# A change to a kernel

A Trainium2 kernel in Tile. Each change is traced through the code before it is run; then its result is given, and at the end why.

## The inputs

From the reference program:

~~~python
D_MODEL = 1024
BATCH = 1
SEQ = 512
DEPTH = 1
CTX_LEN = 256
GRID_W = 64
EPS = 1e-6
CHUNK = 128
A_GROUPS = 8
A_WIDTH = 1024
A_GROUP_DIM = A_WIDTH // A_GROUPS
N_HEADS = 16
N_KV_HEADS = 4
HEAD_DIM = 64
B_WIDTH = N_HEADS * HEAD_DIM
KV_WIDTH = N_KV_HEADS * HEAD_DIM
WINDOW = 128
BLOCK = 128
ROPE_BASE = 10000.0
N_EXPERTS = 16
CAPACITY_FACTOR = 2
D_EXPERT = 2048
OFF_U = 0
OFF_VA = OFF_U + A_WIDTH
OFF_Q = OFF_VA + A_WIDTH
OFF_K = OFF_Q + B_WIDTH
OFF_VB = OFF_K + KV_WIDTH
OFF_GATE = OFF_VB + KV_WIDTH
IN_COLS = OFF_GATE + 2 * D_MODEL
kernel_name = "hybrid_gmlp_window_gqa_ec_moe_dit"
_drawn_inputs = setup_inputs
def setup_inputs(seed: int = 0) -> dict:
    key = jax.random.key(seed)
    ks = jax.random.split(key, 24)
    f32 = jnp.float32
    D = D_MODEL
    def nrm(k, shape, s):
        return jax.random.normal(k, shape, f32) * s
    return {
        "x": nrm(ks[0], (BATCH, SEQ, D), 1.0),
        "c": nrm(ks[1], (BATCH, D), 1.0),
        "ctx": nrm(ks[2], (BATCH, CTX_LEN, D), 1.0),
        "c_ctx": nrm(ks[3], (D,), 1.0),
        "w_ada": nrm(ks[4], (DEPTH, D, 6 * D), 0.3 * D ** -0.5),
        "b_ada": nrm(ks[5], (DEPTH, 6 * D), 0.02),
        "norm1_g": 1.0 + nrm(ks[6], (DEPTH, D), 0.05),
        "w_in": nrm(ks[7], (DEPTH, D, IN_COLS), D ** -0.5),
        "b_merge_gate": nrm(ks[8], (DEPTH, 2 * D), 0.02),
        "gmlp_ln_g": 1.0 + nrm(ks[9], (DEPTH, A_WIDTH), 0.05),
        "gmlp_ln_b": nrm(ks[10], (DEPTH, A_WIDTH), 0.02),
        "w_spatial": nrm(ks[11], (DEPTH, A_GROUPS, CHUNK, CHUNK), CHUNK ** -0.5),
        "b_spatial": nrm(ks[12], (DEPTH, A_GROUPS, CHUNK), 0.02),
        "attn_sink": nrm(ks[13], (DEPTH, N_HEADS), 0.5),
        "w_proj_a": nrm(ks[14], (DEPTH, A_WIDTH, D), A_WIDTH ** -0.5),
        "w_proj_b": nrm(ks[15], (DEPTH, B_WIDTH, D), B_WIDTH ** -0.5),
        "w_out": nrm(ks[16], (DEPTH, D, D), D ** -0.5),
        "norm2_g": 1.0 + nrm(ks[17], (DEPTH, D), 0.05),
        "w_router": nrm(ks[18], (DEPTH, D, N_EXPERTS), D ** -0.5),
        "w_exp_gate": nrm(ks[19], (DEPTH, N_EXPERTS, D, D_EXPERT), D ** -0.5),
        "w_exp_up": nrm(ks[20], (DEPTH, N_EXPERTS, D, D_EXPERT), D ** -0.5),
        "w_exp_down": nrm(ks[21], (DEPTH, N_EXPERTS, D_EXPERT, D), D_EXPERT ** -0.5),
        "final_g": 1.0 + nrm(ks[22], (D,), 0.05),
    }
def setup_inputs(seed=0):
    import zlib
    import numpy as np
    out = dict(_drawn_inputs(seed))
    spreads = {}
    factors = {'ctx': 8.0,
     'c_ctx': 6.148,
     'b_ada': 5.619,
     'norm1_g': 8.0,
     'b_merge_gate': 8.0,
     'gmlp_ln_g': 8.0,
     'gmlp_ln_b': 8.0,
     'b_spatial': 8.0,
     'attn_sink': 8.0,
     'w_proj_b': 3.535,
     'norm2_g': 8.0}
    for name, (base, spread) in spreads.items():
        noise = np.random.default_rng([zlib.crc32(name.encode()), seed]).standard_normal(out[name].shape)
        drawn = base * np.exp(spread * noise) if base else spread * noise
        out[name] = __import__('jax').numpy.asarray(drawn.astype(out[name].dtype))
    for name, factor in factors.items():
        out[name] = (out[name] * factor).astype(out[name].dtype)
    return out
~~~

## The kernel

This version passes the check below. Parts that the changes do not touch are left out, as marked.

~~~python
import numpy as np
import concourse.bass as bass
import concourse.tile as tile
from concourse import mybir
F32 = mybir.dt.float32
F32R = mybir.dt.float32r
AF = mybir.ActivationFunctionType
ALU = mybir.AluOpType
AX = mybir.AxisListType
PSUM = bass.MemoryType.PSUM
P = 128
D = 1024
T = 512
NT = 4
CT = 2
KD = 8
H = 16
G = 4
DH = 64
E = 16
CAP = 64
DE = 2048
EPS = 1e-6
NEG = -1e30
NS = 26
KEEP = 24
PARTS = (0, 9, 11, 15, 24)
SLOTS = (
# ... lines 29 to 37 left out
TAB_MASK = 0
TAB_C = 1152
TAB_S = 1408
TAB_IOTA = 1664
TAB_ID = 1728
TAB_N = 1856
C_BADA = 0
C_N1 = 16
C_C = 24
C_CCTX = 32
C_BG = 40
C_N2 = 56
C_LG = 64
C_LB = 72
C_FG = 80
C_N = 88
C_FIRST = 40
def shape_tables():
# ... lines 56 to 71 left out
    iota = np.tile(np.arange(1, CAP + 1, dtype=np.float32), (P, 1))
    return np.concatenate([mask.reshape(P, -1), cos.reshape(P, -1), sin.reshape(P, -1),
                           iota, np.eye(P, dtype=np.float32)], axis=1).astype(np.float32)
def bc_rows(ap1d, n):
    return bass.AP(tensor=ap1d.tensor, offset=ap1d.offset, ap=[[0, P], [1, n]])
def layer(tc, I, out, dbg=None):
# ... lines 78 to 80 left out
    with ExitStack() as st:
        cp = st.enter_context(tc.tile_pool(name="cp", bufs=1))
        sm = st.enter_context(tc.tile_pool(name="sm", bufs=6))
        tiny = st.enter_context(tc.tile_pool(name="tiny", bufs=12))
        psb = st.enter_context(tc.tile_pool(name="psb", bufs=4, space=PSUM))
        ps2 = st.enter_context(tc.tile_pool(name="ps2", bufs=2, space=PSUM))
        st.enter_context(tc.manual_schedule())
        homes = iter(SLOTS)
        slots = ExitStack()
        slot_pools = {i: (slots if i < KEEP else st).enter_context(tc.tile_pool(name=f"slot{i}", bufs=1))
                      for i in (*range(KEEP, NS), *range(KEEP))}
        def W(dt=F32):
            return slot_pools[next(homes)].tile([P, 2048], dt, name="w")
        def S(dt=F32):
            return sm.tile([P, 512], dt, name="s")
        def V(n=4):
            t = tiny.tile([P, 16], F32, name="v")
            return t[:, :n]
        def B(dt=F32):
            return psb.tile([P, 512], dt, name="b")
        def B2():
            return ps2.tile([P, 1024], F32, name="b2")
        def split(hi, lo, raw, eng=dve):
            act.activation(hi, raw, AF.Copy)
            eng.tensor_tensor(lo, raw, hi.bitcast(F32), ALU.subtract)
        def mm3(o, sh, sl, mh, ml, first, last):
            pe.matmul(o, sh, mh, start=first, stop=False)
            pe.matmul(o, sh, ml, start=False, stop=False)
            pe.matmul(o, sl, mh, start=False, stop=last)
        tab = W()
        tab2 = cp.tile([P, TAB_N - TAB_IOTA], F32, name="tab2")
# ... lines 112 to 117 left out
        idr = cp.tile([P, P], F32R, name="idr")
        dve.tensor_copy(idr, idt)
        mhalf = cp.tile([P, 1], F32, name="mhalf")
# ... lines 121 to 123 left out
        silu_c = cp.tile([P, KD], F32, name="silu_c")
        vT = cp.tile([P, C_N], F32, name="vT")
        modT = cp.tile([P, 16, 2], F32, name="modT")
        sink = cp.tile([P, H], F32, name="sink")
# ... lines 128 to 149 left out
        def load(i):
            if i >= len(chunks) or i in raws:
                return
            r = W()
# ... lines 154 to 167 left out
        def prep(i, piece=None):
            if i >= len(chunks) or i in split_done and i not in partial:
                return
            load(i)
            by_row = lambda w: w.rearrange("p (k c) -> p k c", c=512 if i < 2 or i >= 30 else 256)
            if i not in split_done:
                split_done[i] = (by_row(W(F32R)), by_row(W(F32R)))
                partial[i] = 0
            hi, lo = split_done[i]
            k0 = partial[i]
            k1 = hi.shape[1] if piece is None else k0 + hi.shape[1] // 4
            split(hi[:, k0:k1], lo[:, k0:k1], by_row(raws[i])[:, k0:k1], dve if piece is None else gp)
            partial[i] = k1
            if k1 == hi.shape[1]:
                del partial[i]
        partial = {}
        tiles = {}
        def prep_tile(i):
            c, f = divmod(i, 2)
            if c >= 30 or i in tiles:
                return
            load(c)
            hl_ = W(F32R)
            rv = raws[c].rearrange("p (k c) -> p k c", k=KD)[:, :, f * P:(f + 1) * P]
            hi, lo = [hl_[:, x * D:(x + 1) * D].rearrange("p (k c) -> p k c", k=KD) for x in range(2)]
            split(hi, lo, rv)
            tiles[i] = (hi, lo)
        xs = [W(), W()]
# ... lines 196 to 204 left out
        def load_ada(h):
            for i in range(4):
                w = W()
                for j in range(2):
                    k = 2 * i + j
                    wv = w[:, j * D:(j + 1) * D].rearrange("p (m c) -> p m c", m=2)
                    src = I["w_ada"][0, k * P:(k + 1) * P, 0:2048].rearrange("p (m a c) -> a p m c", m=2, a=2)[h]
                    sp.dma_start(wv, src)
                ada[h, i] = w
# ... lines 214 to 221 left out
        sp.dma_start(rows2[C_LB - C_FIRST:C_LB - C_FIRST + 8, :], I["gmlp_ln_b"][0].rearrange("(r p) -> r p", p=P))
        sp.dma_start(rows2[C_FG - C_FIRST:C_FG - C_FIRST + 8, :], I["final_g"].rearrange("(r p) -> r p", p=P))
        def rstd_of(ss, n):
            m = V(1)
            dve.tensor_scalar(m, ss, 1.0 / n, EPS, ALU.mult, ALU.add)
            r = V(1)
            gp.tensor_tensor(r, m, mhalf, ALU.pow)
            return r
        def sum_sq(xt):
            scr = B2()
            ss = V(1)
            act.activation(scr, xt, AF.Square, accum_out=ss)
            return ss
        def scale_rows(xt, ss):
            r = rstd_of(ss, D)
            dve.tensor_scalar(xt, xt, r, None, ALU.mult)
# ... lines 238 to 244 left out
        def mod_rows(h, i):
            if i == 0:
                pms[h] = b2m[:, :512] if h else B()
            for m in range(2):
                for j in range(2):
                    o = 32 * (2 * j + m)
                    pe.matmul(pms[h][o:o + 32, :], sT[:, 2 * i + j, :], ada[h, i][:, j * D + m * 512:j * D + (m + 1) * 512],
                              start=(i == 0), stop=(i == 3))
        def mod_cols(h, fill=lambda: None):
# ... lines 254 to 261 left out
            mv = modT.rearrange("p (m q) c -> p m q c", m=2)[:, :, 4 * h:4 * h + 4]
            bv = vT[:, C_BADA:C_BADA + 16].rearrange("p (m q) -> p m q", m=2)[:, :, 4 * h:4 * h + 4]
            for c in range(2):
                dve.tensor_tensor(mv[:, :, :, c], ptv[:, 0, :, :, c], bv, ALU.add)
                dve.tensor_tensor(mv[:, :, :, c], ptv[:, 1, :, :, c], mv[:, :, :, c], ALU.add)
            for c in range(2):
                dve.scalar_tensor_tensor(mv[:, 1, :, c], mv[:, 1, :, c], 1.0,
                                         vT[:, C_N1 + 4 * h:C_N1 + 4 * h + 4], ALU.add, ALU.mult)
        def mod_x(h, preps=0):
            for k in range(4 * h, 4 * h + 5):
                if k < 4 * h + 4:
                    dve.tensor_scalar(hr(k), hr(k), modT[:, 8 + k, 0:1], modT[:, k, 0:1], ALU.mult, ALU.add)
                    act.activation(hh(k), hr(k), AF.Copy)
                    if k % 4 < preps:
                        prep(0, 0)
                if k > 4 * h:
                    dve.tensor_tensor(hl(k - 1), hr(k - 1), hh(k - 1).bitcast(F32), ALU.subtract)
        cr, chi, clo = W(), W(F32R), W(F32R)
        def mod_ctx(h):
            for k in range(4 * h, 4 * h + 4):
                c = slice(k * 256, (k + 1) * 256)
                dve.tensor_scalar(cr[:, c], cr[:, c], modT[:, 8 + k, 1:2], modT[:, k, 1:2], ALU.mult, ALU.add)
            c = slice(h * D, (h + 1) * D)
            split(chi[:, c], clo[:, c], cr[:, c])
        K2 = [W(F32R) for _ in range(3)]
        Vs = W()
        vv = Vs[:, :6 * 256].rearrange("p (t g d) -> p t g d", t=6, g=G)
        def rope(o, src, t, nh, eng=dve):
# ... lines 290 to 297 left out
            for b in range(2):
                sb_ = sinT[:, t, :, b, :][:, None].to_broadcast([P, nh, 2, 16])
                dve.tensor_tensor(tv[:, :, :, b, :], sv[:, :, :, 1 - b, :], sb_, ALU.mult)
            eng.tensor_tensor(o, o, tmp[:, :n], ALU.add)
        KS = {}
        def stack_keys(kt, src):
            kh, kl = S(F32R), S(F32R)
            KS[kt] = (kh, kl)
            khv = kh[:, :512].rearrange("p (g x d) -> p g x d", g=G, x=2)
            klv = kl[:, :512].rearrange("p (g x d) -> p g x d", g=G, x=2)
            sb_ = src.rearrange("p (g d) -> p g d", g=G)[:, :, None, :].to_broadcast([P, G, 2, DH])
            act.activation(khv, sb_, AF.Copy, scale=0.125)
            for x in range(2):
                dve.scalar_tensor_tensor(klv[:, :, x, :], src.rearrange("p (g d) -> p g d", g=G), 0.125,
                                         khv[:, :, x, :].bitcast(F32), ALU.mult, ALU.subtract)
        def turn_keys(kt):
            for x, kk in enumerate(KS.pop(kt)):
                p = B(F32R)
                for g in range(G):
                    pe.transpose(p[:, g * P:(g + 1) * P], kk[:, g * P:(g + 1) * P], idr)
                if kt < 2:
                    d = K2[2].rearrange("p (x g j q) -> p x g j q", x=2, g=G, j=2)[:, x, :, kt, :]
                else:
                    d = K2[x].rearrange("p (g j q) -> p g j q", g=G, j=NT)[:, :, kt - 2, :]
                act.activation(d, p.bitcast(F32).rearrange("p (g q) -> p g q", g=G), AF.Copy)
        def turn_rows():
            p = B2()
            n = C_N - C_FIRST
            pe.transpose(p[:, :n], rows2, idt[:n, :n])
            dve.tensor_copy(vT[:, C_FIRST:], p[:, :n])
        def turn_ctx():
            for i in range(4):
                p = B2()[:, :512]
                for j in range(2):
                    for t in range(CT):
                        k = 2 * i + j
                        pe.transpose(p[:, (2 * j + t) * P:(2 * j + t + 1) * P],
                                     xc[:, t * D + k * P:t * D + (k + 1) * P], idt)
                if i % 2:
                    act.activation(cr[:, i * 512:(i + 1) * 512], p, AF.Copy)
                else:
                    dve.tensor_copy(cr[:, i * 512:(i + 1) * 512], p)
# ... lines 340 to 344 left out
        for t in range(NT + 1):
            if t < NT:
                x_r[t] = rstd_of(x_ss[t], D)
            if t == NT - 1:
                dve.tensor_copy(vT[:, :C_FIRST], pv[:, :C_FIRST])
            if t:
                dve.tensor_scalar(xt_(t - 1), xt_(t - 1), x_r[t - 1], None, ALU.mult)
        act.activation(silu_c, vT[:, C_C:C_C + 8], AF.Silu)
        act.activation(sT[:, :, 0:1], silu_c[:, :, None], AF.Copy)
        act.activation(sT[:, :, 1:2], vT[:, C_CCTX:C_CCTX + 8, None], AF.Silu)
        for k in range(KD):
            p = B()
# ... lines 357 to 378 left out
        def project(kt, k):
            wh, wl = split_done[k // 4]
            if kt < 2:
                c0 = k * 256 + kt * P
                a, b = chi[:, c0:c0 + P], clo[:, c0:c0 + P]
            else:
                a, b = hh(k)[:, (kt - 2) * P:(kt - 1) * P], hl(k)[:, (kt - 2) * P:(kt - 1) * P]
            mm3(kp(kt), a, b, wh[:, k % 4, :], wl[:, k % 4, :], k == 0, k == KD - 1)
# ... lines 387 to 402 left out
        todo = [0, 1, 2, 3]
        mod_cols(1, lambda: [project(0, todo.pop(0)) for _ in range(2)])
        mod_x(1)
        kps[1] = B2()
# ... lines 407 to 412 left out
        def key_tile(kt):
            act.activation(vv[:, kt], kp(kt)[:, 256:].rearrange("p (g d) -> p g d", g=G), AF.Copy)
            if kt < 2:
                stack_keys(kt, kp(kt)[:, :256])
            else:
                kr = S()
                rope(kr[:, :256], kp(kt)[:, :256], kt - 2, G)
                stack_keys(kt, kr[:, :256])
# ... lines 421 to 428 left out
        QT = {}
        def project_tiles(ci, evict, ahead):
            for t in range(NT):
                wh, wl = split_done[ci]
                p = B()
                for k in range(KD):
                    mm3(p[:, :256], hh(k)[:, t * P:(t + 1) * P], hl(k)[:, t * P:(t + 1) * P],
                        wh[:, k, :], wl[:, k, :], k == 0, k == KD - 1)
                    if k % 2:
                        if stages:
                            stages.pop(0)()
                        if k == 1:
                            ahead(t)
# ... lines 442 to 456 left out
                def parts():
                    act.activation(q2v[:, :, 0, :], qrv, AF.Copy)
                    eng.tensor_tensor(q2v[:, :, 1, :], qrv, q2v[:, :, 0, :].bitcast(F32), ALU.subtract)
                def turn():
                    pt_ = B(F32R)
                    for h in range(4):
                        pe.transpose(pt_[:, h * P:(h + 1) * P], q2[:, h * P:(h + 1) * P], idr)
                    act.activation(qv[:, :, t * P:(t + 1) * P],
                                   pt_.bitcast(F32).rearrange("p (h t) -> p h t", h=4), AF.Copy)
                return [lambda: rope(qr[:, :256], p[:, :256], t, 4, eng), parts, lambda: None, turn]
            return project_tiles(ci, evict, lambda t: prep(ci + 1, t))
        VA = []
# ... lines 469 to 472 left out
            def evict(t, p):
                d = VA[t // 2][:, (t % 2) * D + c * 256:(t % 2) * D + (c + 1) * 256]
                return [lambda: act.activation(d, p[:, :256], AF.Copy)]
            def ahead(t):
                if c < 3:
                    prep(ci + 1, t)
                elif t in (0, 2):
                    prep_tile(20 + t // 2)
            return project_tiles(ci, evict, ahead)
        yb = []
        SMX = {}
        lg_slots = [W() for _ in range(3)]
        lg_bufs = [lg_slots[i // 3][:, (i % 3) * 644:(i % 3 + 1) * 644] for i in range(8)]
        def attn_scores(g, n):
# ... lines 487 to 492 left out
            for r in range(4):
# ... lines 494 to 504 left out
                dve.tensor_tensor_reduce(s[:, :w_], p[:, 256:256 + w_], mask[:, c0:c0 + w_],
                                         -1.0, sk, ALU.add, ALU.min, mx[:, r:r + 1])
                sm_t.append(s)
                yield
        def attn_exp(g, n):
            sm_t, mx, kts = SMX[g, n]
            w_ = len(kts) * P + 1
            den = V(4)
            SMX[g, n] += (den,)
            for r in range(4):
                act.activation(sm_t[r][:, :w_], sm_t[r][:, :w_], AF.Exp, bias=mx[:, r:r + 1], scale=-1.0,
                               accum_out=den[:, r:r + 1])
                yield
        def attn_norm(g, n):
            sm_t, mx, kts, den = SMX[g, n]
            w_ = len(kts) * P
            for r in range(4):
                if r % 2 == 0:
                    rd = V(2)
                    dve.reciprocal(rd, den[:, r:r + 2])
                if r == 3:
                    act.activation(sm_t[r][:, :w_], sm_t[r][:, :w_], AF.Copy, scale=rd[:, 1:2])
                else:
                    dve.tensor_scalar(sm_t[r][:, :w_], sm_t[r][:, :w_], rd[:, r % 2:r % 2 + 1], None, ALU.mult)
                yield
        def attn_out(g, blk):
            sm_t, mx, kts, den = SMX.pop((g, blk))
            if g % 2 == 0 and blk == 0:
                yb.append(W())
            y = B()
            ss = {}
            def weigh(j):
                s = ss.pop(j)
                for h in range(2):
                    pe.matmul(y[h * 64:(h + 1) * 64, :256], vv[:, kts[j], g, :], s[:, h * 256:(h + 1) * 256],
                              start=(j == 0), stop=(j == len(kts) - 1))
# ... lines 541 to 559 left out
        def filler():
            for g in range(1, G):
                yield from q_chunk(g)
            for c in range(4):
                yield from va_chunk(c)
# ... lines 565 to 597 left out
        while stages:
            stages.pop(0)()
        wsp, wst = W(), None
        wsr = wsp[:, :D].rearrange("p (g q) -> p g q", g=8)
# ... lines 602 to 613 left out
        def fold_bias():
            for a in range(2):
                p = B()
                pe.matmul(p, ones, wsT[:, a * 4:a * 4 + 4, :], start=True, stop=True)
                for g in range(a * 4, a * 4 + 4):
                    dve.scalar_tensor_tensor(bsp[:, g, :], p[:, g % 4 * P:(g % 4 + 1) * P], vT[:, C_LB + g:C_LB + g + 1],
                                             bsp[:, g, :], ALU.mult, ALU.add)
        va = lambda t: VA[t // 2][:, (t % 2) * D:(t % 2 + 1) * D]
        def ln_tile(t):
            act.activation(va(t), va(t), AF.Gelu_apprx_tanh)
            bs = V(12)
            for a in range(2):
                dve.bn_stats(bs[:, a * 6:a * 6 + 6], va(t)[:, a * 512:(a + 1) * 512])
            mv = V(2)
            dve.bn_aggr(mv, bs)
            m, r = V(1), V(1)
            dve.tensor_scalar(m, mv[:, 1:2], EPS, None, ALU.add)
            gp.tensor_tensor(r, m, mhalf, ALU.pow)
            dve.tensor_scalar(va(t), va(t), mv[:, 0:1], r, ALU.subtract, ALU.mult)
        ya_hi, ya_lo = [W(F32R), W(F32R)], [W(F32R), W(F32R)]
        us = {}
        def u_tile(g):
            wh, wl = tiles[20 + g]
            p = B()
            for k in range(KD):
                mm3(p, wh[:, k], wl[:, k], hh(k), hl(k), k == 0, k == KD - 1)
            prep_tile(22 + g)
            load((22 + g) // 2 + 1)
            us[g] = S()
            act.activation(us[g][:, :512], p, AF.Gelu_apprx_tanh)
        def mix_tile(g):
            u = us.pop(g)
            pmx = B()
            for n in range(NT):
                pe.matmul(pmx[:, n * P:(n + 1) * P], va(n)[:, g * P:(g + 1) * P], wsT[:, g, :], start=True, stop=True)
            tmp = S()
            dve.scalar_tensor_tensor(tmp[:, :512].rearrange("p (n q) -> p n q", n=NT),
                                     pmx.rearrange("p (n q) -> p n q", n=NT), vT[:, C_LG + g:C_LG + g + 1],
                                     bsp[:, g, None, :].to_broadcast([P, NT, P]), ALU.mult, ALU.add)
            dve.tensor_tensor(u[:, :512], u[:, :512], tmp[:, :512], ALU.mult)
            split(ya_hi[g // 4][:, (g % 4) * T:(g % 4 + 1) * T], ya_lo[g // 4][:, (g % 4) * T:(g % 4 + 1) * T],
                  u[:, :512])
        ln_tile(0)
# ... lines 657 to 668 left out
        sh2c, a2c, g2c = [cp.tile([P, KD], F32, name=n) for n in ("sh2c", "a2c", "g2c")]
        macc = {}
        a2x, sh2x, n2x = vT[:, 0:KD], vT[:, KD:2 * KD], vT[:, 3 * KD:4 * KD]
        sp.dma_start(n2x.rearrange("p (h j) -> p h j", h=2), I["norm2_g"][0].rearrange("(h p j) -> p h j", h=2, j=4))
        adas = {}
        def mod_load(i):
            if i >= 16:
                return
            h, k = divmod(i, KD)
            if k == 0:
                macc[h] = W()
                gp.memset(macc[h], 0.0)
                sp.dma_start(macc[h][0:1, :], I["b_ada"][0:1, 2048 + h * 2048:4096 + h * 2048])
            adas[i] = W()
            sp.dma_start(adas[i], I["w_ada"][0, k * P:(k + 1) * P, 2048 + h * 2048:4096 + h * 2048])
        def mod_step(i):
            h, k = divmod(i, KD)
            w = adas.pop(i)
            for a in range(2):
                c = slice(a * D, (a + 1) * D)
                dve.scalar_tensor_tensor(macc[h][:, c], w[:, c], silu_c[:, k:k + 1], macc[h][:, c], ALU.mult, ALU.add)
        msum = {}
        def mod_sum(h):
# ... lines 692 to 694 left out
            if h == 0:
                for a in range(2):
                    p = B()
                    c = slice(a * 512, (a + 1) * 512)
                    pe.matmul(p, ones, m[:, c], start=True, stop=True)
                    dve.tensor_copy(g1b[:, c], p)
            p = B()
            for j in range(4):
                pe.matmul(p[32 * j:32 * j + 32, :], ones[:, :32], m[:, j * 512:(j + 1) * 512], start=True, stop=True)
            msum[h] = S()
            dve.tensor_copy(msum[h], p)
        def mod_turn(h):
            by_4 = lambda v: v.rearrange("p (j q) -> p j q", q=4)
            def turned(cols):
                p = B()
                for q in range(4):
                    pe.transpose(p[:, q * P:(q + 1) * P], msum[h][:, cols(q)], idt)
                return p.rearrange("p (q j c) -> p j q c", q=4, j=4)[:, :, :, 0]
            pv = turned(lambda q: slice(q * P, (q + 1) * P))
            px = turned(lambda q: slice(q, 512, 4))
            if h == 0:
                dve.tensor_copy(by_4(sh2c), pv[:, 2:])
                dve.tensor_copy(by_4(sh2x), px[:, 2:])
            else:
                dve.scalar_tensor_tensor(by_4(a2x), px[:, :2], 1.0, by_4(n2x), ALU.add, ALU.mult)
                dve.scalar_tensor_tensor(by_4(a2c), pv[:, :2], 1.0, by_4(vT[:, C_N2:C_N2 + KD]), ALU.add, ALU.mult)
                dve.tensor_copy(by_4(g2c), pv[:, 2:])
                wt = S()[:, :KD * E].rearrange("p (k e) -> p k e", k=KD)
                dve.tensor_tensor(wt, wr, sh2c[:, :, None].to_broadcast([P, KD, E]), ALU.mult)
                dve.tensor_tensor(wr, wr, a2c[:, :, None].to_broadcast([P, KD, E]), ALU.mult)
                dve.tensor_reduce(part, wt.rearrange("p k e -> p e k"), axis=AX.X, op=ALU.add)
        pos = cp.tile([P, NT, E], F32, name="pos")
        part = pos[:, 1]
        def shift_logits():
            ones = S()[:, :P]
            gp.memset(ones, 1.0)
            p = B()
            pe.matmul(p[:, :E], ones, part, start=True, stop=True)
            dve.tensor_copy(lc, p[:, :E])
        mA = [W(), W()]
# ... lines 735 to 739 left out
        wr = cp.tile([P, KD, E], F32, name="wr")
        lc = cp.tile([P, E], F32, name="lc")
        sp.dma_start(wr, I["w_router"][0].rearrange("(k p) e -> p k e", p=P))
        mod_load(0)
        for side in range(2):
            yh, yl = (yah, yal) if side == 0 else (ybh, ybl)
            for c in range(4):
                i0 = 28 + side * 16 + 4 * c
                if side == 1 and c % 2 == 0:
                    mg_hi.append(W(F32R))
                    mg_lo.append(W(F32R))
                zs = []
                for u_ in range(4):
                    f = 2 * c + u_ % 2
                    wh, wl = tiles[i0 + u_]
                    p = B()
                    ah, al = (hh, hl) if u_ < 2 else (yh, yl)
                    for k in range(KD):
                        mm3(p, wh[:, k], wl[:, k], ah(k), al(k), k == 0, k == KD - 1)
                    prep_tile(i0 + u_ + 2)
                    load((i0 + u_ + 2) // 2 + 1)
                    if side == 0:
                        mod_load(c * 4 + u_ + 1)
                    if side == 1 and c == 0 and u_ == 0:
                        yb_hi, yb_lo = [W(F32R), W(F32R)], [W(F32R), W(F32R)]
                        for i in range(2):
                            split(yb_hi[i], yb_lo[i], yb[i])
                    if u_ < 2:
                        z = S()
                        zs.append(z)
                        act.activation(z, p, AF.Sigmoid, bias=vT[:, C_BG + side * 8 + f:C_BG + side * 8 + f + 1])
                    else:
                        z = zs[u_ - 2]
# ... lines 773 to 775 left out
                        else:
                            dve.tensor_tensor(z, p, z, ALU.mult)
                            dve.tensor_tensor(z, m, z, ALU.add)
                            split(mg_hi[f // 4][:, (f % 4) * T:(f % 4 + 1) * T],
                                  mg_lo[f // 4][:, (f % 4) * T:(f % 4 + 1) * T], z)
                    if side == 0:
# ... lines 782 to 786 left out
                    if (side, c, u_) == (1, 2, 1):
                        shift_logits()
                    if side == 1 and c == 3 and u_ in (1, 2):
                        for q in range(4):
                            prep(29 + u_, q)
# ... lines 792 to 798 left out
        NP = E * 24
        GATE, ROWS = 15, 0
# ... lines 801 to 805 left out
        def slot(i, n=1):
            a = max(p for p in PARTS if p <= i)
            return parts[a][:, (i - a) * 2048:(i - a + n) * 2048]
        def longest(t):
            if t < KEEP:
                return 4
            if t < 48 or t >= NP - 4:
                return 1
            return 2 if t < 96 or t >= NP - 8 else 4
        runs = []
        t, before = 0, {}
        for src, m in blocks:
            a = 0
            while a < m:
                n = 1
                while a + n < m and n < longest(t) and home[t + n] == home[t] + n and home[t + n] not in PARTS:
                    n += 1
                need = max(before.get(home[t + x], -1) for x in range(n)) + 1
# ... lines 824 to 829 left out
        def load_runs(wanted):
            while coming and wanted(coming[0]):
                t, n, src, _ = coming.pop()
                sp.dma_start(slot(home[t], n), src)
                coming.extend([r for r in [next(runs, None)] if r])
        def open_ring():
            slots.close()
            for a, b in zip(PARTS, PARTS[1:]):
                pool = st.enter_context(tc.tile_pool(name=f"part{a}", bufs=1, reuse_waits="tile"))
                parts[a] = pool.tile([P, (b - a) * 2048], F32, name="part")
            load_runs(lambda r: r[0] < KEEP)
        mgh = lambda k: mg_hi[k // 4][:, (k % 4) * T:(k % 4 + 1) * T]
        mgl = lambda k: mg_lo[k // 4][:, (k % 4) * T:(k % 4 + 1) * T]
        acc = [W(), W()]
        xacc = lambda t: acc[t // 2][:, (t % 2) * D:(t % 2 + 1) * D]
        for t in range(NT):
            sp.dma_start(xacc(t), I["x"][0, t * P:(t + 1) * P, :])
        load(32)
        load(33)
        xnw = []
        xn = lambda t: xnw[t // 2][:, (t % 2) * D:(t % 2 + 1) * D]
        rstd2 = cp.tile([P, NT], F32, name="rstd2")
        aff = cp.tile([P, NT, E], F32, name="aff")
        def out_cols(t, c0, n, hooks):
            p = B()[:, :n]
            for k in range(KD):
                wh, wl = split_done[30 + c0 // 512 * 2 + k // 4]
                c = slice(c0 % 512, c0 % 512 + n)
                mm3(p, mgh(k)[:, t * P:(t + 1) * P], mgl(k)[:, t * P:(t + 1) * P], wh[:, k % 4, c], wl[:, k % 4, c],
                    k == 0, k == KD - 1)
                if k + 1 in hooks:
                    hooks[k + 1]()
            return p
        def add_cols(t, c0, n, p):
            c = slice(c0, c0 + n)
            u = S()[:, :n]
            dve.tensor_tensor(u, p, g1b[:, c], ALU.mult)
            dve.tensor_tensor(xacc(t)[:, c], xacc(t)[:, c], u, ALU.add)
            scr = S()
            s1 = V(1)
            act.activation(scr[:, :n], xacc(t)[:, c], AF.Square, accum_out=s1)
            return s1
        def add_squares(t, c0, n, s1):
            m = V(1)
            if t in MS:
                dve.scalar_tensor_tensor(m, s1, 1.0 / D, MS[t], ALU.mult, ALU.add)
            else:
                dve.tensor_scalar(m, s1, 1.0 / D, EPS, ALU.mult, ALU.add)
            MS[t] = m
            if c0 + n == D:
                gp.tensor_tensor(rstd2[:, t:t + 1], m, mhalf, ALU.pow)
        MS = {}
        XT = {}
        lgb = [B2(), B2()]
        lg = lambda t: lgb[t // 2][:, (t % 2) * 512:(t % 2) * 512 + E]
        def turn_cols(t, c0, n, eng):
            p = B()
            for k in range(n // P):
                pe.transpose(p[:, k * P:(k + 1) * P], xacc(t)[:, c0 + k * P:c0 + (k + 1) * P], idt)
            XT[t, c0] = S()
            if eng is act:
                act.activation(XT[t, c0][:, :n], p[:, :n], AF.Copy)
            else:
                dve.tensor_copy(XT[t, c0][:, :n], p[:, :n])
        strips = {}
        fold = pos[:, 0]
        dve.tensor_reduce(fold, idt.rearrange("p (j c) -> p c j", j=4)[:, :E], axis=AX.X, op=ALU.add)
        def logit_cols(t, c0, n):
            x = XT.pop((t, c0))
            if n == 512:
                p = B()
                w = wr.rearrange("p k e -> p (k e)")
                for k in range(4):
                    pe.matmul(p[32 * k:32 * k + 32, :P], w[:, k * E:k * E + 32], x[:, k * P:(k + 1) * P],
                              start=True, stop=True)
                dve.tensor_copy(x[:, :P], p[:, :P])
                strips[t] = x
                return
            for i in range(n // P):
                k = c0 // P + i
                pe.matmul(lg(t), x[:, i * P:(i + 1) * P], wr[:, k, :], start=False, stop=(k == KD - 1))
        def add_strips(t):
            pe.matmul(lg(t), strips.pop(t)[:, :P], fold, start=True, stop=False)
        cur = [S(), S()]
        def soft_exp(t):
            l = V(E)
            dve.scalar_tensor_tensor(l, lg(t), rstd2[:, t:t + 1], lc, ALU.mult, ALU.add)
            nm = V(1)
            dve.tensor_reduce(nm, l, axis=AX.X, op=ALU.max, negate=True)
            ex, sm_ = V(E), V(1)
            act.activation(ex, l, AF.Exp, bias=nm, accum_out=sm_)
            return ex, sm_
        def soft_end(t, ex, sm_):
            rs = V(1)
            dve.reciprocal(rs, sm_)
            dve.tensor_scalar(aff[:, t, :], ex, rs, None, ALU.mult)
        def turn_aff(ts):
            p = B()
            for t in ts:
                pe.transpose(p[:E, t * P:(t + 1) * P], aff[:, t, :], idt)
            c = slice(ts[0] * P, (ts[-1] + 1) * P)
            if len(ts) > 1:
                act.activation(cur[0][:E, c], p[:E, c], AF.Copy)
            else:
                dve.tensor_copy(cur[0][:E, c], p[:E, c])
        def keep_warm(after, n=3):
            w = B()
            pe.matmul(w[:8, :8], after[:E, :8], one_t[:, :8], start=True, stop=True)
            w = B()
            for _ in range(n):
                pe.matmul(w, idr, idr[:, None, :].to_broadcast([P, 4, P]), start=True, stop=True)
        one_t = S()[:E]
        gp.memset(one_t, 1.0)
        act.activation(V(1), mhalf, AF.Exp)
        units = [(t, c0, n) for c0, n in ((0, 512), (512, 256), (768, 256)) for t in range(NT)]
        for i, (t, c0, n) in enumerate(units):
            before = units[i - 1] if i else None
            hooks = {4: lambda: turn_cols(*before, act), 7: lambda: logit_cols(*before)} if i else {}
            if strips:
                hooks[3] = lambda: add_strips(units[i - 2][0])
            p = out_cols(t, c0, n, hooks)
            soft = soft_exp(t - 1) if c0 == 768 and t else None
            s1 = add_cols(t, c0, n, p)
            if soft:
                soft_end(t - 1, *soft)
            add_squares(t, c0, n, s1)
            if i < 2:
                for q in range(4):
                    prep(32 + i // 1, q)
        turn_cols(*units[-1], dve)
        turn_aff([0, 1, 2])
        logit_cols(*units[-1])
        soft_end(3, *soft_exp(3))
        turn_aff([3])
        open_ring()
        for i in range(CAP // 8):
            m8 = V(8)
            a, b = cur[i % 2], cur[1 - i % 2]
            dve.max(m8[:E], a[:E, :T])
            dve.match_replace(b[:E, :T], m8[:E], a[:E, :T], -1.0)
            if i > 2:
                keep_warm(m8)
        sel, cs = S(), S()
        dve.tensor_scalar(sel[:E, :T], cur[0][:E, :T], 0.0, None, ALU.is_lt)
        keep_warm(sel, 4)
        pp = [B(), B()]
        for a in range(2):
            c = slice(a * 256, (a + 1) * 256)
            dve.tensor_tensor_scan(cs[:E, c], one_t[:, c], sel[:E, c], cs[:E, 255:256] if a else 0.0, ALU.mult, ALU.add)
            if a == 0:
                keep_warm(cs, 2)
            dve.tensor_tensor(sel[:E, c], cs[:E, c], sel[:E, c], ALU.mult)
            for t in (2 * a, 2 * a + 1):
                pe.transpose(pp[a][:, t % 2 * E:(t % 2 + 1) * E], sel[:E, t * P:(t + 1) * P], idt[:E, :E])
        for a in range(2):
            act.activation(pos[:, 2 * a:2 * a + 2], pp[a][:, :2 * E].rearrange("p (t e) -> p t e", t=2), AF.Copy)
        XE = {}
        def one_hot(e, scale=None):
            oh = S()[:, :512].rearrange("p (t s) -> p t s", t=NT)
            for t in range(NT):
                o = oh[:, t].rearrange("p (h s) -> p h s", h=2)
                if scale is None:
                    dve.tensor_scalar(o, iota, pos[:, t, e:e + 1], None, ALU.is_equal)
                else:
                    dve.tensor_scalar(o, iota, pos[:, t, e:e + 1], scale[:, t:t + 1], ALU.is_equal, ALU.mult)
            return oh
        def to_modulated(e, p, ks, c0=0):
            for k in ks:
                j, h = k % 4, k // 4
                dve.tensor_scalar(XE[e][0][:, j, h], p[:, j * P - c0 + h * CAP:j * P - c0 + (h + 1) * CAP],
                                  a2x[:, k:k + 1], sh2x[:, k:k + 1], ALU.mult, ALU.add)
        def by_feature():
            return S()[:, :512].rearrange("p (j h s) -> p j h s", j=4, h=2)
        def gather_first():
            oh = one_hot(0, rstd2)
            ps, xe = [B(), B()], S()
            XE[0] = by_feature(), None
            def part(a, t):
                for h in range(2):
                    x = xacc(t)[:, h * 512:(h + 1) * 512].rearrange("p (c b j) -> p b c j", b=2, j=2)[:, a]
                    pe.matmul(ps[a][h * 64:(h + 1) * 64, :256], oh[:, t, :64], x,
                              start=(t == 0), stop=(t == NT - 1))
            for a, t in ((0, 0), (1, 0), (0, 1), (1, 1), (0, 2), (0, 3)):
                part(a, t)
            dve.tensor_copy(xe[:, :P], ps[0][:, :P])
            act.activation(xe[:, P:256], ps[0][:, P:256], AF.Copy)
            part(1, 2)
            part(1, 3)
            act.activation(xe[:, 256:512], ps[1][:, :256], AF.Copy)
            pt = [B(), B()]
            for j in range(4):
                c = slice(j // 2 * 256 + j % 2, (j // 2 + 1) * 256, 2)
                pe.transpose(pt[j // 2][:, j % 2 * P:(j % 2 + 1) * P], xe[:, c], idt)
            for ks in ((0, 1), (2, 3), (4, 5), (6, 7)):
                a = ks[0] // 2 % 2
                to_modulated(0, pt[a], ks, a * 256)
        OH = {}
        def pick(e):
            OH[e] = (one_hot(e, None if xnw else rstd2), xn if xnw else xacc)
        def gather(e):
            oh, rows_ = OH.pop(e)
            p = B()
            for t in range(NT):
                for h in range(2):
                    pe.matmul(p[h * 64:(h + 1) * 64, :], oh[:, t, :64], rows_(t)[:, h * 512:(h + 1) * 512],
                              start=(t == 0), stop=(t == NT - 1))
            XE[e] = xe = S()
            dve.tensor_copy(xe[:, :P], p[:, :P])
            act.activation(xe[:, P:512], p[:, P:], AF.Copy)
        def gather_turn(e):
            xe = XE[e]
            p = B()
            for j in range(4):
                pe.transpose(p[:, j * P:(j + 1) * P], xe[:, j::4], idt)
            XE[e] = by_feature(), None
            to_modulated(e, p, range(KD))
        def gather_rest(e):
            ohv = one_hot(e, aff[:, :, e])
            pt_ = B()
            for t in range(NT):
                pe.transpose(pt_[:, t * P:(t + 1) * P], ohv[:, t], idt)
            oht = S()
            act.activation(oht[:, :512], pt_, AF.Copy)
            XE[e] = (XE[e][0], oht)
        g2w = []
        def diag_rows(cols, a, w):
            ones = S()[:, :w]
            gp.memset(ones, 1.0)
            dg = S()
            gp.tensor_tensor(dg.rearrange("p (k c) -> p k c", k=4), idt[:, None, :].to_broadcast([P, 4, P]),
                             cols[:, a * 4:a * 4 + 4, None].to_broadcast([P, 4, P]), ALU.mult)
            return ones, dg
        def spread(o, cols):
            for a in range(2):
                ones, dg = diag_rows(cols, a, P)
                p = B()
                pe.matmul(p, ones, dg, start=True, stop=True)
                dve.tensor_copy(o[:, a * 512:(a + 1) * 512], p)
        def spread_halves(o, cols):
            p = B()
            for a in range(2):
                ones, dg = diag_rows(cols, a, 64)
                pe.matmul(p[a * 64:(a + 1) * 64, :], ones, dg, start=True, stop=True)
            dve.tensor_copy(o, p)
        def settle_gate():
            spread_halves(g2w[0][:, :512], g2c)
        def settle_rows():
            xnw.extend([slot(ROWS), slot(ROWS + 1)])
            for t in range(NT):
                act.activation(xn(t), xacc(t), AF.Copy, scale=rstd2[:, t:t + 1])
        def take(i):
            if i == 3 * KD + 2:
                settle_rows()
            load_runs(lambda r: r[3] <= i)
            return slot(home[i])
        HT = {}
        def up_half(e, before):
            xt = XE[e][0]
            pp_ = []
            for m in range(2):
                p = B2()
                pp_.append(p)
                for k in range(KD):
                    w = take(e * 24 + m * 8 + k)
                    x = xt[:, k % 4, k // 4, :]
                    wv = w.rearrange("p (h c n j) -> p h n c j", h=2, n=2, j=4)
                    for n in range(2):
                        for h in range(2):
                            pe.matmul(p[h * 64:(h + 1) * 64, n * 512:(n + 1) * 512], x, wv[:, h, n],
                                      start=(k == 0), stop=(k == KD - 1))
                    if e == E - 1 and m == 1 and k in (2, 4):
                        for c in range(2):
                            preset(k // 2 - 1, c)
                    if m == 1 and k == 4 and e + 1 < E:
                        pick(e + 1)
                    if before and m == 0 and k in (3, 6):
                        add_rows(*before, (0, 1) if k == 3 else (2, 3))
            hs = []
            for n in range(2):
                s = S()
                act.activation(s[:, :512], pp_[0][:, n * 512:(n + 1) * 512], AF.Silu)
                dve.tensor_tensor(s[:, :512], s[:, :512], pp_[1][:, n * 512:(n + 1) * 512], ALU.mult)
                hs.append(s)
            HT[e] = hs
        def turn_hidden(e):
            hT = []
            both = B2() if e == E - 1 else None
            for n in range(2):
                p = B() if both is None else both[:, n * 512:(n + 1) * 512]
                for j in range(4):
                    pe.transpose(p[:, j * P:(j + 1) * P], HT[e][n][:, j:512:4], idt)
                s = g2w[0][:, D + n * 512:D + (n + 1) * 512]
                if n:
                    act.activation(s, p, AF.Copy)
                else:
                    dve.tensor_copy(s, p)
                hT.append(s.rearrange("p (j h s) -> p j h s", j=4, h=2))
            HT[e] = hT
        def down(e, between):
            hT = HT[e]
            if e == E - 1:
                yb2 = B2()
                y = yb2[:, :512]
                LAST[3, 1], LAST[3, 0] = y, yb2[:, 512:]
            else:
                y = B()
            for i in range(KD):
                w = take(e * 24 + 16 + i)
                for j in range(2):
                    (h, n), r = divmod(i // 2, 2), i % 2 * 2 + j
                    for c in range(2):
                        pe.matmul(y[c * 64:(c + 1) * 64, :], hT[n][:, r, h, :],
                                  w[:, j * D + c * 512:j * D + (c + 1) * 512],
                                  start=(i == 0 and j == 0), stop=(i == KD - 1 and j == 1))
                between(i)
            if e == E - 1:
                preset(3, 0)
            yw = S()[:, :512]
            dve.tensor_tensor(yw, y, g2w[0][:, :512], ALU.mult)
            return yw
        LAST, two = {}, []
        def preset(t, c):
            if (t, c) not in LAST:
                LAST[t, c] = B()
            pe.matmul(LAST[t, c], idt, xacc(t)[:, c * 512:(c + 1) * 512], start=True, stop=False)
        def put_back(e, yw, ts):
            ps = {}
            for t in ts:
                for c in range(2):
                    ps[t, c] = B()
                    r = slice(c * 64, (c + 1) * 64)
                    pe.matmul(ps[t, c], XE[e][1][r, t * P:(t + 1) * P], yw[r, :], start=True, stop=True)
            return ps
        def add_rows(e, yw, ts):
            ps = put_back(e, yw, ts)
            for (t, c), p in ps.items():
                x = xacc(t)[:, c * 512:(c + 1) * 512]
                dve.tensor_tensor(x, x, p, ALU.add)
        gather_first()
        pend = None
        for e in range(E):
            if e == E - 1:
                fg = xnw[0][:, :D]
                spread(fg, vT[:, C_FG:C_FG + KD])
            up_half(e, pend)
            if e + 1 < E:
                gather(e + 1)
            if e == 0:
                g2w.append(slot(GATE))
            turn_hidden(e)
            if e + 1 < E:
                gather_turn(e + 1)
            def ahead(i):
                if i == 1 and e == 0:
                    gather_rest(0)
                if i == 2 and e == 0:
                    settle_gate()
                if i == 4 and e + 1 < E:
                    gather_rest(e + 1)
                if i == 1 and e == E - 1:
                    two.append(B2())
                    for c in range(2):
                        LAST[2, c] = two[0][:, c * 512:(c + 1) * 512]
                        preset(2, c)
            pend = (e, down(e, ahead))
        e, yw = pend
        scr = S()
        sq, fr = {}, {}
        cols = lambda t, c: xacc(t)[:, c * 512:(c + 1) * 512]
        def finish(t, c):
            r = slice(c * 64, (c + 1) * 64)
            alone = (t, c) == (3, 1)
            pe.matmul(LAST[t, c], XE[e][1][r, t * P:(t + 1) * P], yw[r, :], start=alone, stop=True)
        def add_last():
            dve.tensor_tensor(cols(3, 1), cols(3, 1), LAST[3, 1], ALU.add)
            LAST[3, 1] = cols(3, 1)
        def squares(t):
            for c in ((0, 1) if t != 2 else (0,)):
                s1 = sq[t, c] = V(1)
                p, o = (LAST[t, c], scr[:, :512]) if t != 2 else (two[0], xacc(t))
                act.activation(o, p, AF.Square, scale=1.0 / 32, accum_out=s1)
            m = V(1)
            if t != 2:
                dve.scalar_tensor_tensor(m, sq[t, 0], EPS, sq[t, 1], ALU.add, ALU.add)
            else:
                dve.tensor_scalar(m, sq[t, 0], EPS, None, ALU.add)
            fr[t] = V(1)
            gp.tensor_tensor(fr[t], m, mhalf, ALU.pow)
        def close(t):
            for c in range(2):
                dve.scalar_tensor_tensor(cols(t, c), LAST[t, c], fr[t], fg[:, c * 512:(c + 1) * 512], ALU.mult, ALU.mult)
            sp.dma_start(out[0, t * P:(t + 1) * P, :], xacc(t))
        for t in (0, 1, 3, 2):
            for c in range(2):
                finish(t, c)
        squares(0)
        add_last()
        close(0)
        squares(1)
        squares(3)
        close(1)
        squares(2)
        close(3)
        close(2)
_INS = ["x", "c", "ctx", "c_ctx", "w_ada", "b_ada", "norm1_g", "w_in", "b_merge_gate", "gmlp_ln_g", "gmlp_ln_b",
        "w_spatial", "b_spatial", "attn_sink", "w_proj_a", "w_proj_b", "w_out", "norm2_g", "w_router",
        "w_exp_gate", "w_exp_up", "w_exp_down", "final_g"]
def kernel(**inputs):
    import concourse.bacc as bacc
    from concourse.bass_utils import run_bass_kernel_spmd
    nc = bacc.Bacc("TRN2", target_bir_lowering=False, num_devices=1, dynamic_dma_scratch_size=64)
    arrays, aps = {}, {}
    for name in _INS + ["tab"]:
        a = shape_tables() if name == "tab" else np.ascontiguousarray(inputs[name])
        arrays[f"in_{name}_dram"] = a
        aps[name] = nc.dram_tensor(f"in_{name}_dram", a.shape, mybir.dt.from_np(a.dtype), kind="ExternalInput").ap()
    o = nc.dram_tensor("out_0_dram", (1, T, D), F32, kind="ExternalOutput").ap()
    with tile.TileContext(nc) as tc:
        layer(tc, aps, o)
    r = run_bass_kernel_spmd(nc, [arrays], core_ids=[0])
    return r.results[0]["out_0_dram"]
~~~

## The check

Each version is built for the chip and then run in the instruction-level simulator with its race detector on. The run must end, and the outputs must be finite and agree with the reference within bounds. A version can fail by a data race, a semaphore race, a deadlock, NaN or inf, wrong values, a read of memory that it has not written, or a refusal by the build. The simulator fills memory that was never written with NaN and refuses most reads of bytes that still belong to an earlier tile. Tile gives a tile its slot at its first write; tiles of one tag take their slots in the order in which the code first writes them, while other ready work may be reordered; a deadlock over slots is found when the kernel is built.

## Change 1, to the kernel above

~~~diff
--- before.py
+++ after.py
@@ -1027,7 +1027,7 @@
         def pick(e):
             OH[e] = (one_hot(e, None if xnw else rstd2), xn if xnw else xacc)
         def gather(e):
-            oh, rows_ = OH.pop(e)
+            oh, rows_ = OH[e]
             p = B()
             for t in range(NT):
                 for h in range(2):
@@ -1044,11 +1044,13 @@
             XE[e] = by_feature(), None
             to_modulated(e, p, range(KD))
         def gather_rest(e):
-            ohv = one_hot(e, aff[:, :, e])
+            oh, rows_ = OH.pop(e, (None, None))
+            last = e == E - 1
+            ohv = one_hot(e, aff[:, :, e] if last else None) if last or rows_ is not xn else oh
             pt_ = B()
             for t in range(NT):
                 pe.transpose(pt_[:, t * P:(t + 1) * P], ohv[:, t], idt)
-            oht = S()
+            oht = S(F32 if last else F32R)
             act.activation(oht[:, :512], pt_, AF.Copy)
             XE[e] = (XE[e][0], oht)
         g2w = []
@@ -1146,7 +1148,11 @@
                 preset(3, 0)
             yw = S()[:, :512]
             dve.tensor_tensor(yw, y, g2w[0][:, :512], ALU.mult)
-            return yw
+            if e == E - 1:
+                return yw
+            yh, yl = S(F32R)[:, :512], S(F32R)[:, :512]
+            split(yh, yl, yw)
+            return yh, yl
         LAST, two = {}, []
         def preset(t, c):
             if (t, c) not in LAST:
@@ -1157,14 +1163,16 @@
             for t in ts:
                 for c in range(2):
                     ps[t, c] = B()
-                    r = slice(c * 64, (c + 1) * 64)
-                    pe.matmul(ps[t, c], XE[e][1][r, t * P:(t + 1) * P], yw[r, :], start=True, stop=True)
+                for x in range(2):
+                    for c in range(2):
+                        r = slice(c * 64, (c + 1) * 64)
+                        pe.matmul(ps[t, c], XE[e][1][r, t * P:(t + 1) * P], yw[x][r, :], start=(x == 0), stop=(x == 1))
             return ps
         def add_rows(e, yw, ts):
             ps = put_back(e, yw, ts)
             for (t, c), p in ps.items():
                 x = xacc(t)[:, c * 512:(c + 1) * 512]
-                dve.tensor_tensor(x, x, p, ALU.add)
+                dve.scalar_tensor_tensor(x, p, aff[:, t, e:e + 1], x, ALU.mult, ALU.add)
         gather_first()
         pend = None
         for e in range(E):
~~~

### Trace

1. The diff, hunk by hunk.
- `gather`: `OH.pop(e)` becomes `OH[e]`, so the one-hot tile (tag "s" in pool `sm`, bufs=6) stays in `OH`.
- `gather_rest`: pops `OH` with a default, reuses `oh` where `rows_ is xn`, scales by `aff` only for e=15, and makes `oht` F32R for e<15.
- `down`: for e<15 it adds two "s" tiles, `yh` and `yl`, through `split`, and returns the pair.
- `put_back`: two F32R matmuls per (t, c), x=0 then x=1, into `B()` tiles (tag "b", bufs=4).
- `add_rows`: one DVE `scalar_tensor_tensor` with `aff[:, t, e:e+1]` replaces the add.

2. Does `OH[e]` exist wherever it is read? `pick(e+1)` runs at m=1, k=4 of `up_half(e)` for e=0..14, so keys 1..15 exist before `gather(e+1)`. Key 0 is never made, and `OH.pop(0, (None, None))` gives `rows_` None. `None is not xn` is true, so `one_hot(0, None)` is built. This closes.

3. Could the reused one-hot carry a wrong scale? `pick(1)` runs in `up_half(0)` at i=12, while `settle_rows` fires at i=26 (e=1, m=0, k=2). `OH[1]` therefore holds `rstd2`-scaled rows with `xacc`, and `gather_rest(1)` rebuilds an unscaled tile. `pick(2)` sees `xnw` filled, passes None and stores `xn`, so e=2..14 reuse pure 0/1 values. For e=15, `last` is true and the affinity-scaled tile is rebuilt. The same lambda object `xn` is compared, so the identity test holds.

4. Is the gate applied exactly once? For e<15, `oht` is 0/1 and `dve.scalar_tensor_tensor(x, p, aff[:, t, e:e + 1], x, ALU.mult, ALU.add)` gives p·aff+x. The output partition is the token, the same layout as `aff[:, t, e]`. For e=15, `finish` uses the scaled F32 `oht` and a plain F32 `yw`. Each path gates once.

5. Are the new operands legal? The stationary `oht` and moving `yh`/`yl` are all F32R. `act.activation(oht[:, :512], pt_, AF.Copy)` writes the former; `split` writes `yh` on ScalarE and `yl` on VectorE. The values 0 and 1 survive rounding, and high plus low restores `yw` closely. The DVE instruction has one PSUM tensor, `p`; `x` and the scalar are in SBUF and both start at partition 0. The page on VectorE allows a [P,1] scalar operand. Nothing is refused here.

6. Does the interleaving in `put_back` disturb accumulation? For one t, the order is (x0,c0), (x0,c1), (x1,c0), (x1,c1). c=0 and c=1 have different `B()` tiles, each a 2 KiB bank. The Trainium skill's PSUM page says `first_mm` clears the bank it writes, so c=1's start leaves c=0's bank alone. Within one call of `put_back`, row groups 0-63 and 64-127 never write one bank. Two t values need four "b" tiles, the same number as before.

7. How many "s" tiles are live in a middle expert, say e=5? At the start of `up_half(5)`: features(5), `oht(5)`, `oht(4)`, `yh(4)`, `yl(4)`, which is 5. `add_rows` at k=3 and k=6 retires `oht(4)`, `yh(4)`, `yl(4)`, leaving 2. `pick(6)` makes 3; after the last up matmuls features(5) retires, and `hs` makes 4. `xe(6)` makes 5. `turn_hidden` and `gather_turn` leave `oht(5)`, `oh(6)`, features(6), which is 3. `gather_rest(6)` frees `oh(6)` and then adds `oht(6)`: 3. The tail of `down` adds `yw`, `yh`, `yl`: 6 exactly. The pool holds this.

8. Does e=0 hold, with `settle_gate`? After `gather_rest(0)`: `oh(1)`, features(1), `oht(0)`. `diag_rows` adds `ones` and `dg`: 5. For a=1, one slot is free for the new `ones`, and the new `dg` takes a slot freed by the a=0 matmul already issued. At i=4, `oh(1)` has had its last read in `gather(1)`, so the new `ohv` and `oht(1)` fit.

9. What about the start of e=15, where `spread(fg, ...)` comes before `up_half(15, pend)`? Live tiles after `down(14)`:
- features(15), read by `up_half(15)`;
- `oht(15)`, read by `finish`;
- `oht(14)`, read by `add_rows(14)` inside `up_half(15)`;
- `yh(14)` and `yl(14)`, read there too.

`yw(14)` is free after `split`. That is 5. `diag_rows` then asks for `ones = S()[:, :w]`, written by `gp.memset`: 6. Next `dg = S()`, written by `gp.tensor_tensor`: a seventh of 6. The previous version had `yw(14)` alone in place of `yh` and `yl`, so this point stood at 4+2=6 and fitted.

10. Can one of the six be freed first? `ones` is freed only by `pe.matmul(p, ones, dg, ...)`, which needs `dg`. `oht(14)`, `yh(14)`, `yl(14)` are freed by `put_back` at m=0, k=3 and k=6, after the spread matmul in the code. Even if those matmuls could be moved, their `ps[t, c] = B()` tiles are first written after `spread`'s `p = B()`, whose first write is the blocked matmul. `oht(15)` is kept until the end. Features(15) is freed only after all of `up_half(15)`'s weight matmuls, which stand behind the spread matmul on TensorE, and `st.enter_context(tc.manual_schedule())` is in force. With the written order kept, the circle is: `dg` waits for a slot, the slot waits for TensorE to reach `up_half(15)`, and TensorE waits for `dg`.

11. Do dtypes split the pool so that it escapes? `S(dt)` always passes `name="s"` to `sm`, and F32 and F32R are both 4 bytes. All share the one set of six slots, so the count stands.

12. Weighing: data flow, gating, operands and PSUM groups close. The slot count before expert 15 is seven against six, with every release behind the blocked matmul in written order. That should be met when the kernel is built, before any value exists. The remaining doubt is whether the builder would pull the expert-15 up matmuls ahead of the spread under a manual schedule. The forecast is a deadlock over the "s" slots.

Verdict before the run: it deadlocks (chance of passing: 6 in 100).

### Result

The version deadlocked.

~~~text
DeadlockException: Deadlock detected!
Tile s_8701 (needed by I-8702, InstTensorTensor from kernel.py::1061) is waiting for a slot of tag 's' (without tag= or offset=, a tile's tag is its name) of pool 'sm' (bufs=6); all of that tag's slots are held by s_8468, s_8635, s_8677, s_8695, s_8696, s_8699.
If the tiles on a line above must be live at the same time, raise bufs= for their tag or give some of them another tag.
  line 1255, in kernel: with tile.TileContext(nc) as tc:
~~~

## Trying a fix

Steps 9 and 10 found it: s_8701 is the `dg` of expert 15's `spread`, and the six holders include `yh(14)`, `yl(14)` and `ones`. The spread must follow `add_rows(14)`, which frees three slots, yet precede the presets, which keep all four "b" banks.

~~~diff
--- before.py
+++ after.py
@@ -1100,4 +1100,6 @@
                             pe.matmul(p[h * 64:(h + 1) * 64, n * 512:(n + 1) * 512], x, wv[:, h, n],
                                       start=(k == 0), stop=(k == KD - 1))
+                    if e == E - 1 and m == 1 and k == 0:
+                        spread(fg, vT[:, C_FG:C_FG + KD])
                     if e == E - 1 and m == 1 and k in (2, 4):
                         for c in range(2):
@@ -1179,5 +1181,4 @@
             if e == E - 1:
                 fg = xnw[0][:, :D]
-                spread(fg, vT[:, C_FG:C_FG + KD])
             up_half(e, pend)
             if e + 1 < E:
~~~

At m=1, k=0 only features(15) and `oht(15)` remain, so `ones` and `dg` make four of six. The spread's "b" tiles follow the adds of `add_rows(14)` and are copied out before the presets take four. `fg` is assigned before `up_half(15)` is called and is read only in `close`. The remaining risk is a fault the deadlock hid, such as the rounded F32R operands or a race, which only the run can show. Chance of passing: 88 in 100.

The patched version passed the check.

The pass confirms that the deadlock is gone and that the check finds no second fault behind it; the patched version was not run on a chip. The patch cures the fault and keeps the whole change, giving up only the spread's place before expert 15's weight matmuls. "The spread must follow `add_rows(14)`" is too strong: in expert 14, after `gather_turn(15)` and before `down(14)`, the count has room as well. "Yet precede the presets" is too strong too: the presets at k=2 leave two "b" banks, so the spread need only precede those at k=4.

## Why change 1 failed

A slot of a shared tag is held until its tile's last use, and a tile waiting for a slot holds up the later tiles of its tag and the work that depends on it. In this kernel the matmuls written after the spread's also stayed behind it. The rule follows from the check's description and the message together with the code's order. Before the change, `down` handed on one `yw` instead of two tiles, so the early `spread` fitted with no slot to spare. The repair removes the cycle itself.

On a chip. The build stops while the instructions are being ordered, so no program exists and nothing reaches a chip.

The trace in hindsight. Steps 9 and 10 decided it and hold.

Step 8 is false in its count: "After `gather_rest(0)`: `oh(1)`, features(1), `oht(0)`" and "`diag_rows` adds `ones` and `dg`: 5". `oh(1)` is last read in `gather(1)`, because `gather_rest(1)` builds a fresh `ohv`, so two tiles are live and the pair makes 4. The place still fits.

The doubt in step 12, whether the builder would pull the expert-15 matmuls ahead of the spread, is settled: it did not. The pass of the patched version bears out the other half, that data flow, gating, operands and PSUM groups close.

To carry over. When a change hands more tiles of a shared tag from one loop trip to the next, recount that tag at one-off calls placed before the carried tiles' last reads, such as the `spread` before the last expert, as well as in a middle trip.
